# A change to a kernel

A Trainium2 kernel in raw Bass. Each change is traced through the code before it is run; then its result is given, and at the end why.

## The inputs

From the reference program:

~~~python
D_MODEL = 1024
BATCH = 1
SEQ = 256
DEPTH = 2
DEC_BATCH = 8
DEC_SEQ = 8
PAST_LEN = 2048
PAGE_SIZE = 128
N_A_LAYERS = DEPTH // 2
N_B_LAYERS = DEPTH - N_A_LAYERS
FFN_DIM = 2816
GDN_HEADS = 8
GDN_DK = 128
GDN_DV = 128
GDN_QK_DIM = GDN_HEADS * GDN_DK
GDN_V_DIM = GDN_HEADS * GDN_DV
GDN_CONV_DIM = 2 * GDN_QK_DIM + GDN_V_DIM
GDN_IN_DIM = GDN_CONV_DIM + GDN_V_DIM + 2 * GDN_HEADS
CONV_W = 4
GDN_CHUNK = 64
MLA_HEADS = 8
Q_LORA = 512
KV_LORA = 256
NOPE_DIM = 128
ROPE_DIM = 64
V_HEAD_DIM = 128
QK_HEAD_DIM = NOPE_DIM + ROPE_DIM
ROPE_THETA = 10000.0
Q_BLOCK = 128
EPS = 1e-6
kernel_name = "yoco_gdn_mla_macaron_decode_step"
~~~

The reference program's inputs, by name, type and shape:

~~~text
x_prompt: float32 [1, 256, 1024]
x_sample: float32 [8, 8, 1024]
state_gdn: float32 [1, 8, 8, 128, 128]
state_conv: float32 [1, 8, 3, 3072]
cache_ckv: float32 [160, 128, 256]
cache_kpe: float32 [160, 128, 64]
page_table: int32 [8, 16]
norm_pre: float32 [2, 3, 1024]
norm_post: float32 [2, 3, 1024]
ffn_in: float32 [2, 2, 1024, 5632]
ffn_out: float32 [2, 2, 2816, 1024]
gdn_w_in: float32 [1, 1024, 4112]
gdn_conv_w: float32 [1, 4, 3072]
gdn_dt_bias: float32 [1, 8]
gdn_a_log: float32 [1, 8]
gdn_norm: float32 [1, 128]
gdn_w_out: float32 [1, 1024, 1024]
mla_kvin_norm: float32 [1024]
mla_w_dkv: float32 [1024, 320]
mla_kv_norm: float32 [256]
mla_w_uk: float32 [256, 1024]
mla_w_uv: float32 [256, 1024]
mla_w_dq: float32 [1, 1024, 512]
mla_q_norm: float32 [1, 512]
mla_w_uq: float32 [1, 512, 1536]
mla_w_o: float32 [1, 1024, 1024]
~~~

## The kernel

This version passes the check below. Parts that the changes do not touch are left out, as marked.

~~~python
from contextlib import ExitStack
import numpy as np
import concourse.bass as bass
from concourse import mybir
from concourse.alu_op_type import AluOpType as ALU
ACT = mybir.ActivationFunctionType
AX = mybir.AxisListType
F32 = mybir.dt.float32
F32R = mybir.dt.float32r
I32 = mybir.dt.int32
P = 128
D_MODEL, SEQ, DEC_B, DEC_S = 1024, 256, 8, 8
FFN_DIM, HEADS, CONV_W = 2816, 8, 4
PAST, PAGE, KV_LORA, ROPE, NOPE, Q_LORA = 2048, 128, 256, 64, 128, 512
NSMP = DEC_B * DEC_S
TOK = SEQ + NSMP
# ... lines 17 to 20 left out
SCALE = (NOPE + ROPE) ** -0.5
NPAGES = DEC_B * (PAST // PAGE)
SEQ_PAGES = PAST // PAGE
NLEV = 7
PADW = SEQ + 3 + DEC_B * (DEC_S + 3)
# ... lines 26 to 34 left out
CONSTS = [("ident", P), ("mask_p", P), ("mask_s", NSMP), ("level", NLEV * P), ("reset", TOK),
          ("cos", TOK), ("sin", TOK), ("rot", P), ("own", DEC_B), ("causal", P), ("smask", DEC_B // 2 * NSMP), ("pick", 4 * HEADS)]
# ... lines 37 to 46 left out
def constants():
    c = np.zeros((P, CW), np.float32)
    def put(name, a):
        c[:a.shape[0], COFF[name]:COFF[name] + a.shape[1]] = a
    j, i = np.arange(P)[:, None], np.arange(P)[None, :]
    put("ident", np.eye(P, dtype=np.float32))
    put("mask_p", (j <= i).astype(np.float32))
    js, is_ = np.arange(NSMP)[:, None], np.arange(NSMP)[None, :]
    same = js // DEC_S == is_ // DEC_S
    put("mask_s", (same & (js <= is_)).astype(np.float32))
    lev = [((j // (2 * s) == i // (2 * s)) & (j % (2 * s) < s) & (i % (2 * s) >= s)) for s in 2 ** np.arange(NLEV)]
    put("level", np.concatenate(lev, 1).astype(np.float32))
    reset = np.ones(TOK, np.float32)
    reset[[0, P] + list(range(SEQ, TOK, DEC_S))] = 0
    put("reset", np.tile(reset, (HEADS, 1)))
    half = ROPE // 2
    inv = np.float32(10000.0) ** (-np.arange(half, dtype=np.float32) / np.float32(half))
    pos = np.concatenate([np.arange(SEQ), np.tile(PAST + np.arange(DEC_S), DEC_B)]).astype(np.float32)
    ang = (inv[:, None] * pos[None, :]).astype(np.float32)
    put("cos", np.tile(np.cos(ang), (4, 1)))
    put("sin", np.tile(np.sin(ang), (4, 1)))
    r = np.zeros((P, P), np.float32)
    for o in (0, ROPE):
# ... lines 70 to 73 left out
    pick = np.zeros((P, 4 * HEADS), np.float32)
    pick[:, 2 * HEADS - 1] = 1
    put("pick", pick)
    put("own", (np.arange(NSMP)[:, None] // DEC_S == np.arange(DEC_B)[None, :]).astype(np.float32))
    put("causal", np.where(i <= j, 0.0, NEG).astype(np.float32))
    key, t = np.arange(NSMP), np.arange(DEC_S)
    ok = (key[None, None, None, :] // DEC_S == np.arange(DEC_B)[:, None, None, None]) \
        & (key[None, None, None, :] % DEC_S <= t[None, None, :, None])
    ok = np.broadcast_to(ok, (DEC_B, HEADS, DEC_S, NSMP)).reshape(DEC_B // 2, P, NSMP).transpose(1, 0, 2)
    put("smask", np.where(ok, 0.0, NEG).astype(np.float32).reshape(P, -1))
    return c
def build(nc, io):
    ctx = ExitStack()
    with ctx:
        def sb(name, shape, dt=F32, where=ctx):
            return where.enter_context(nc.sbuf_tensor(name, shape, dt))
        def sem(name):
            return ctx.enter_context(nc.semaphore(name))
# ... lines 92 to 111 left out
        kpeT = sb("kpeT", [ROPE, TOK])
        ctok = sb("ctok", [P, 3, KV_LORA])
        pages = sb("pages", [1, NPAGES], I32)
        ident = con[:, 0:P]
# ... lines 116 to 130 left out
        H2 = 2 * KT * TOK
        AW = 27672
        arena = sb("arena", [P, AW], F32, s2)
        s2.close()
        s3 = ExitStack()
        h_plain = sb("h_plain", [P, H2], F32, s3)
        ol_hi = sb("ol_hi", [P, 2 * HEADS, TOK], F32R, s3)
        ol_lo = sb("ol_lo", [P, 2 * HEADS, TOK], F32R, s3)
        marena = sb("marena", [P, AW - H2 - 2 * 2 * HEADS * TOK], F32, s3)
        s3.close()
        ctx.enter_context(nc.sbuf_tensor("arena_end", [P, AW], F32))
        psum = ctx.enter_context(nc.psum_tensor("psum", [P, 8, 512], F32))
        bank = [psum[:, i, :] for i in range(8)]
# ... lines 144 to 160 left out
        def load_chunk(sp, c0, pair=0):
            c = c0 + 2 * pair
            if c0 >= 2:
                sp.wait_ge(lo_ready, c - 1)
            sp.dma_start(raw[c0 % 2][:, :], io["wts"][bass.ds(c, 1), :, :].rearrange("a p n -> p (a n)")) \
              .then_inc(raw_landed[c0 % 2], 16)
        def split_hi(act, c0, pair=0):
# ... lines 168 to 172 left out
            act.activation(w_hi[c0 % 2][:, :], raw[c0 % 2][:, :], ACT.Copy).then_inc(hi_ready, 1)
        def split_lo(eng, c0, pair=0):
            if isinstance(pair, int) and c0 + 2 * pair >= NCHUNK:
                return
            eng.wait_ge(hi_ready, c0 + 2 * pair + 1)
            eng.wait_ge(lo_ready, c0 + 2 * pair)
            eng.tensor_tensor(w_lo[c0 % 2][:, :], raw[c0 % 2][:, :], w_hi[c0 % 2][:, :].bitcast(F32),
# ... lines 180 to 369 left out
        def ffn_pe(pe, f, stat_q=None, late=None):
# ... lines 371 to 391 left out
            def down(c0, k, pair=0, **kw):
                srcs = [(hid_hi[:, bass.ds(k + q, 1), :].rearrange("p a t -> p (a t)"),
                         hid_lo[:, bass.ds(k + q, 1), :].rearrange("p a t -> p (a t)")) for q in range(2)]
# ... lines 395 to 405 left out
        def ffn_act(act, f):
            c = BASE[f"ffn{f}"]
            def tile(i, c0, t, pair=0, j=0):
# ... lines 409 to 416 left out
                act.activation(hid_hi[:, bass.ds(t, 1), :].rearrange("p a t -> p (a t)"), f_h[i][:, :], ACT.Copy) \
# ... lines 418 to 428 left out
        def ffn_dve(dve, f):
            c = BASE[f"ffn{f}"]
            def tile(i, c0, t, pair=0):
# ... lines 432 to 439 left out
                one = lambda a: a[:, bass.ds(t, 1), :].rearrange("p a t -> p (a t)")
# ... lines 441 to 461 left out
        A_Q = H2
# ... lines 463 to 466 left out
        hist = arena[:, A_HIST:A_HIST + 24 * DEC_B * 3].rearrange("p (t b c) -> p t b c", t=24, b=DEC_B)
        A_CB = A_HIST + 24 * DEC_B * 3
# ... lines 469 to 473 left out
        assert A_X + GT <= AW
        B_OFF = [A_CB + i * CONVN for i in range(4)] + [A_HIST] + [A_X + i * CONVN for i in range(3)]
        assert A_HIST + CONVN <= A_CB and A_X + 3 * CONVN <= AW
# ... lines 477 to 480 left out
        row = lambda n: y[0:HEADS, n, :]
        def at(off, n, parts=P):
# ... lines 483 to 487 left out
        VX = [at(o, DEC_B * P, NSMP).rearrange("p (b v) -> p b v", b=DEC_B) for o in (GT, A_X)]
# ... lines 489 to 492 left out
        S0 = at(A_PRE, G * DEC_B * P).rearrange("p (h b v) -> p h b v", h=G, b=DEC_B)
# ... lines 494 to 500 left out
        assert A_HIST + 4 * G * P + G * NSMP + NG * G * 9 <= A_COL
# ... lines 502 to 511 left out
        UT = [(0, P), (P, P), (SEQ, NSMP)]
# ... lines 513 to 539 left out
        def gdn_in_pe(pe):
# ... lines 541 to 554 left out
            for k, r in enumerate([b_row, row(6), row(7), g_row]):
                for u, (t0, n) in enumerate(UT):
                    last = pe.matmul(bank[5][0:n, (k * 3 + u) * 8:(k * 3 + u) * 8 + 8], r[:, t0:t0 + n],
                                     ident[0:HEADS, 0:HEADS], start=True, stop=True)
# ... lines 559 to 566 left out
        def gdn_in_act(act):
# ... lines 568 to 587 left out
            def chunk(i, t, c0, pair):
                for n in range(2):
                    act.wait_ge(pre_ready, 2 * (t + n + 1))
                    act.wait_ge(qkv_ready, 2 * (t + n) + 2)
                    one = pre[:, bass.ds(t + n, 1), 0:CONVN].rearrange("p a n -> p (a n)")
                    w0 = par[:, bass.ds(POFF["conv"] + CONV_W * (t + n), 1)]
# ... lines 594 to 611 left out
        def gdn_in_dve(dve):
# ... lines 613 to 615 left out
            pv = pre[:, :, 3 + SEQ:PADW].rearrange("p t (b c) -> p t b c", b=DEC_B)
# ... lines 617 to 643 left out
            to_last(SEQ, DEC_B, DEC_S)
# ... lines 645 to 647 left out
            def front(i, t, c0, pair=0):
                dve.wait_ge(chunk_done, c0 + 2 * pair + 1)
                for n in range(2):
                    b = bank[2 * (c0 % 2) + n]
                    one = pre[:, bass.ds(t + n, 1), :].rearrange("p a n -> p (a n)")
                    dve.tensor_tensor(one[:, 3:3 + SEQ], b[:, 0:SEQ], r_pre[:, 0:SEQ], ALU.mult).then_inc(pre_ready, 1)
                    dve.tensor_tensor(one[:, 3 + SEQ:].rearrange("p (b c) -> p b c", b=DEC_B)[:, :, 3:],
                                      b[:, SEQ:TOK].rearrange("p (b c) -> p b c", b=DEC_B),
                                      r_pre[:, SEQ:TOK].rearrange("p (b c) -> p b c", b=DEC_B), ALU.mult) \
                       .then_inc(pre_ready, 1)
                for w in range(1, CONV_W):
                    for n in range(2):
# ... lines 660 to 663 left out
                        one = pre[:, bass.ds(t + n, 1), w:w + CONVN].rearrange("p a n -> p (a n)")
                        dve.scalar_tensor_tensor(out=cb[2 * i + n], in0=one,
                                                 scalar=par[:, bass.ds(POFF["conv"] + CONV_W * (t + n) + w, 1)],
                                                 in1=cb[2 * i + n], op0=ALU.mult, op1=ALU.add).then_inc(conv_step, 1)
            def silu(i, t):
                for n in range(2):
                    c, e = C_OFF[2 * i + n], E_OFF[2 * i + n]
                    dve.wait_ge(sig_ready, t + n + 1)
                    one = qkvz[:, bass.ds(t + n, 1), :].rearrange("p a n -> p (a n)")
                    dve.tensor_tensor(one[:, 0:SEQ], arena[:, c:c + SEQ], arena[:, e:e + SEQ], ALU.mult).then_inc(qkv_ready, 1)
                    smp = lambda o: arena[:, o + SEQ + 3:o + SEQ + 3 + DEC_B * (DEC_S + 3)] \
                        .rearrange("p (b c) -> p b c", b=DEC_B)[:, :, 0:DEC_S]
                    dve.tensor_tensor(one[:, SEQ:TOK].rearrange("p (b c) -> p b c", b=DEC_B), smp(c), smp(e), ALU.mult) \
# ... lines 677 to 703 left out
        def gdn_in_pool(pool):
# ... lines 705 to 710 left out
            pool.tensor_copy(pack[:, :, 0, :], pre[:, :, SEQ:SEQ + 3]).then_inc(packed, 1)
            pv = pre[:, :, 3 + SEQ:PADW].rearrange("p t (b c) -> p t b c", b=DEC_B)
            pool.tensor_copy(pack[:, :, 1:9, :], pv[:, :, :, DEC_S:DEC_S + 3]).then_inc(packed, 1)
            pool.wait_ge(packed, 2)
            pool.dma_start(io["conv_t"], arena[:, A_PACK:A_PACK + 24 * 27]).then_inc(pack_out, 16)
            pool.wait_ge(qkv_ready, QK0 + 48)
            pool.dma_start(at(A_PRE, G * DEC_B * P), io["s0"][0]).then_inc(s0_landed, 16)
# ... lines 718 to 721 left out
        def qk_pe(pe, z):
# ... lines 723 to 731 left out
            else:
                pe.wait_ge(qk_r, 1)
                for t in range(8 * (z - 2), 8 * (z - 2) + 8):
# ... lines 735 to 738 left out
                    pe.matmul(bank[5 + t % 3][:, 0:TOK], ident[0:NQK, t:t + 1].to_broadcast([NQK, P]), q_row,
# ... lines 740 to 761 left out
        def core_pe(pe, g):
# ... lines 763 to 776 left out
            for i in range(G):
                pick = ident[0:HEADS, G * g + i:G * g + i + 1].to_broadcast([HEADS, P])
# ... lines 779 to 791 left out
            for u, (t0, n) in enumerate(UT):
                if u > 0:
                    pe.wait_ge(ltqt_ready, 6 * g + 2 * u)
                for i in range(G):
                    pe.transpose(bank[TKB[u][0]][0:n, i * P:(i + 1) * P], k(i, u), ident)
                for i in range(G):
                    last = pe.transpose(bank[TKB[u][1]][0:n, i * P:(i + 1) * P], v(i, u), ident)
# ... lines 799 to 807 left out
            def transpose_p(lv, u):
                n = UT[u][1]
                pe.wait_ge(pq_ready, pq_at(g, lv, u))
                for i in range(G):
                    last = pe.transpose(ebank(u)[:, i * n:(i + 1) * n], U(PM, i, u), ident[0:n, 0:n])
                last.then_inc(q_done, 1)
            for lv in range(NLEV + 1):
                for u in range(3):
                    n = UT[u][1]
                    if (lv, u) in SI:
# ... lines 818 to 820 left out
                        for i in range(G):
                            rhs = ident[0:n, 0:n] if lv == 0 else U(PM, i, u)
# ... lines 823 to 860 left out
            for i in range(G):
                for b in range(DEC_B):
                    tb = slice(b * DEC_S, (b + 1) * DEC_S)
                    pe.matmul(so[:, i, :, tb], S0[:, i, b, :], NQ(g)[:, i, :, tb], start=(i == 0 and b == 0),
                              stop=False, skip_group_check=True)
                last = pe.matmul(so[:, i, 0, :], VB[2][0:NSMP, i, :], U(QM, i, 2), start=False, stop=False,
                                 skip_group_check=True)
# ... lines 868 to 874 left out
            for i in range(G):
                last = pe.transpose(bank[7][0:NSMP, i * P:(i + 1) * P], VNT[:, i, :], ident)
# ... lines 877 to 885 left out
            for i in range(G):
                last = pe.matmul(so[:, i, 1, :], VN2[:, i, :], U(QT, i, 2), start=False, stop=True, skip_group_check=True)
# ... lines 888 to 890 left out
            for i in range(G):
# ... lines 892 to 897 left out
                if i == 2:
                    pe.wait_ge(o_r, g + 1)
                    pe.wait_ge(e_dve, NE_DVE * g + 6)
                    for n in range(G):
                        pe.matmul(bank[OWB[n]][:, 0:TOK], ident[0:G, n:n + 1].to_broadcast([G, P]), o_row,
# ... lines 903 to 910 left out
        def core_act(act, g):
# ... lines 912 to 915 left out
            act.activation(DT[:, :, 0:SEQ], DT[:, :, 0:SEQ], ACT.Exp).then_inc(dt_exp, 1)
            act.activation(DT[0:NSMP, :, SEQ:TOK], DT[0:NSMP, :, SEQ:TOK], ACT.Exp).then_inc(dt_exp, 1)
            act.wait_ge(qg_ready, 2 * G * (g + 1))
            act.wait_ge(pad_ready, g + 1)
            for lv in range(1, NLEV + 1):
                for u in range(3):
                    t0, n = UT[u]
                    if (lv, u) in XI:
                        act.wait_ge(x_done, NST * g + SI[(lv, u)] + 1)
                        src = bank[3 * u][:, 0:512] if u < 2 else bank[6][0:NSMP, 0:G * NSMP]
                        act.activation(XM[0:n, :, t0:t0 + n], src.rearrange("p (h n) -> p h n", h=G), ACT.Copy) \
                           .then_inc(x_taken, 1)
                    if (lv - 1, u) in XI:
                        act.wait_ge(q_done, len(XS) * g + XI[(lv - 1, u)] + 1)
                        src = bank[3 * u + 2][:, 0:512] if u < 2 else bank[7][0:NSMP, G * NSMP:2 * G * NSMP]
                        act.activation(QM[0:n, :, t0:t0 + n], src.rearrange("p (h n) -> p h n", h=G), ACT.Copy) \
# ... lines 932 to 934 left out
            act.activation(NW1, e(0, P), ACT.Copy).then_inc(e_act, 1)
            act.wait_ge(e_pe, NE_PE * g + 3)
            act.activation(NQ(g)[:, :, 0, :], e(2, NSMP), ACT.Copy).then_inc(e_act, 1)
            act.wait_ge(e_pe, NE_PE * g + 4)
            act.activation(S1, e(3, P), ACT.Copy).then_inc(e_act, 1)
            act.wait_ge(e_pe, NE_PE * g + 6)
            act.activation(VNT, bank[6][:, :].rearrange("p (h w n) -> p h w n", h=G, w=2)[:, :, 0, :], ACT.Copy) \
# ... lines 942 to 946 left out
        def core_dve(dve, g):
# ... lines 948 to 979 left out
            dve.tensor_copy(EGL[:, g, :, :], EG[:, :, SEQ - 1:TOK:DEC_S]).then_inc(pad_ready, 1)
        def core_dve2(dve, g):
            for lv, u in STEPS:
# ... lines 983 to 987 left out
                if lv == 0:
                    idb = ident[0:n, 0:n].unsqueeze(1).to_broadcast([n, G, n])
# ... lines 990 to 999 left out
            hs = slice(G * g, G * g + G)
# ... lines 1001 to 1009 left out
            dve.tensor_copy(y[:, hs, P:SEQ], e(1, P)).then_inc(e_dve, 1)
# ... lines 1011 to 1015 left out
            dve.tensor_copy(y[:, hs, SEQ:TOK], bank[6][:, :].rearrange("p (h w n) -> p h w n", h=G, w=2)[:, :, 1, :]) \
# ... lines 1017 to 1019 left out
            def spread(i):
# ... lines 1021 to 1023 left out
                dve.tensor_tensor(VX[i % 2], VN2[:, i, :].unsqueeze(1).to_broadcast([NSMP, DEC_B, P]),
                                  cc("own", DEC_B, NSMP).unsqueeze(2).to_broadcast([NSMP, DEC_B, P]), ALU.mult) \
# ... lines 1026 to 1054 left out
        def core_dve_qg(dve, g):
            dve.wait_ge(eg_ready, G * (g + 1))
            dve.wait_ge(tk_done, 3 * (g + 1))
            for i in range(G):
                dve.tensor_tensor(QG1(g)[:, i, :], qkvz[:, G * g + i, P:SEQ], EG[:, i, P:SEQ], ALU.mult).then_inc(qg_ready, 1)
                dve.tensor_tensor(NQ(g)[:, i, 1, :], qkvz[:, G * g + i, SEQ:TOK], EG[:, i, SEQ:TOK], ALU.mult) \
                   .then_inc(qg_ready, 1)
        def core_pool(pool, g):
# ... lines 1063 to 1079 left out
            for i in range(G):
                pool.tensor_tensor(S0[:, i, :, :], S0[:, i, :, :],
                                   EGL[:, g, i, 1:9].unsqueeze(2).to_broadcast([P, DEC_B, P]), ALU.mult).then_inc(s0_decayed, 1)
            pool.wait_ge(st_out, G * (g + 1))
            pool.dma_start(io["sgp"][g], at(G * P, G * P)).then_inc(sp_out, 16)
            pool.wait_ge(s0_ready, 2 * G * (g + 1))
            pool.dma_start(io["sgs"][g], at(A_PRE, G * DEC_B * P)).then_inc(ss_out, 16)
            if g + 1 < NG:
                pool.wait_ge(ss_out, 16 * (g + 1))
                pool.dma_start(at(A_PRE, G * DEC_B * P), io["s0"][g + 1]).then_inc(s0_landed, 16)
# ... lines 1090 to 1092 left out
        def gout_act(act):
# ... lines 1094 to 1096 left out
            for h in range(HEADS):
                act.activation(h_hi[:, h, :], y[:, h, :], ACT.Copy).then_inc(oh_ready, 1)
# ... lines 1099 to 1112 left out
        kp_raw, kp_c, kp_s = (y[0:ROPE, n, :] for n in range(3))
# ... lines 1114 to 1116 left out
        def kv_pe_late(pe):
# ... lines 1118 to 1121 left out
            pe.matmul(bank[5][0:ROPE, 0:TOK], con[0:ROPE, COFF["rot"]:COFF["rot"] + ROPE], kp_raw, start=True, stop=True) \
# ... lines 1123 to 1137 left out
        def kv_dve(dve):
# ... lines 1139 to 1147 left out
            dve.tensor_tensor(kp_raw, bank[7][0:ROPE, 0:TOK], r_pre[0:ROPE, :], ALU.mult).then_inc(kv_taken, 1)
# ... lines 1149 to 1151 left out
            dve.tensor_tensor(kp_c, kp_raw, cc("cos", TOK, ROPE), ALU.mult).then_inc(kv_step, 1)
            split_lo(dve, c + 3)
            dve.wait_ge(latent_r, 1)
            for ct in range(2):
                dve.scalar_tensor_tensor(out=ckvT[:, ct, :], in0=ckvT[:, ct, :], scalar=pp("kvn", ct), in1=r_post[:, :],
                                         op0=ALU.mult, op1=ALU.mult).then_inc(kv_ready, 1)
            dve.wait_ge(kv_rot, 1)
            dve.tensor_tensor(kp_s, bank[5][0:ROPE, 0:TOK], cc("sin", TOK, ROPE), ALU.mult).then_inc(kv_step, 1)
            dve.wait_ge(kv_step, 2)
            dve.tensor_tensor(kpeT[:, :], kp_c, kp_s, ALU.add).then_inc(kv_ready, 1)
        def kv_pool(pool):
            pool.wait_ge(kv_ready, 3)
            pool.dma_start(io["ckv_t"], ckvT[:, :, :]).then_inc(kv_out, 16)
            pool.dma_start(io["kpe_t"], kpeT[:, :]).then_inc(kv_out, 16)
        NP = DEC_B // 2
# ... lines 1167 to 1185 stand in the diff
        ptn = raw[RT][0:NSMP, 512:512 + NP * P].rearrange("p (b q) -> p b q", b=NP)
        osb = raw[RT][:, 1024:1024 + KV_LORA]
        ps_ = [yflat[:, i * 256:(i + 1) * 256] for i in range(4)]
        pt_ = [yflat[:, 1024 + i * 256:1024 + (i + 1) * 256].rearrange("p (k q) -> p k q", k=2) for i in range(2)]
        pbuf = [yflat[:, 1536 + i * 512:1536 + (i + 1) * 512] for i in range(2)]
        pst = ssx
        sn = r_post[:, 0:NP * NSMP]
# ... lines 1193 to 1200 stand in the diff
             "qpe_ready", "qnope_hi", "qnope_lo", "uk_done", "qlat_ready", "ctok_t", "ctok_ready"))
        (ps_done, ps_masked, ps_max, ps_exp, ps_norm, pt_done, pt_taken, po_done, po_hi, po_lo) = (sem(n) for n in (
            "ps_done", "ps_masked", "ps_max", "ps_exp", "ps_norm", "pt_done", "pt_taken", "po_done", "po_hi", "po_lo"))
        (q_packed, n_scores, n_stat, n_exp, n_tr, n_trt, n_pv, n_acc) = (sem(n) for n in (
            "q_packed", "new_scores", "new_stat", "new_exp", "new_transposed", "new_t_taken", "new_values",
            "new_acc"))
        (s_done, s_mx, s_exp, s_alpha, s_tr, s_trt, c_tr, c_dve, c_act, pv_page, s_l, s_o, s_nrm, s_ot, s_hi, s_lo) = (
            sem(n) for n in ("scores_done", "unit_max", "numerators", "unit_alpha", "num_transposed", "num_t_taken",
                             "page_transposed", "plain_dve", "plain_act", "values_page", "denominator", "values_merged",
                             "out_normed", "out_transposed", "out_hi", "out_lo"))
        qlat0_ready = sem("qlat0_ready")
        uv_done = sem("uv_done")
        PU = [(h, qt) for h in range(HEADS) for qt in range(2)]
        def mla_q_pe(pe):
            c = BASE["dq"]
            dense_pair(pe, c, [bank[0][:, 0:TOK], bank[1][:, 0:TOK]], [bank[2][:, 0:TOK], bank[3][:, 0:TOK]], 5 * KT, 4)
            for u, (t0, n) in enumerate(UT):
                b = bank[6] if u < 2 else bank[7]
                for ct in range(2):
                    o = (u % 2) * 256 + ct * P
                    last = pe.transpose(b[0:n, o:o + P], ckvT[:, ct, t0:t0 + n], ident)
# ... lines 1222 to 1259 left out
        def mla_q_act(act):
# ... lines 1261 to 1270 left out
            for t in range(4):
                act.wait_ge(dq_n, t + 1)
                act.activation(ol_hi[:, 8 + t, :], qd[:, t, :], ACT.Copy).then_inc(qn_hi, 1)
            c = BASE["uq"]
            for half_ in range(2):
                act.wait_ge(chunk_done, c + 1 + half_)
                for n in range(4):
                    act.activation(ol_hi[:, 4 * half_ + n, :], bank[4 * half_ + n][:, 0:TOK], ACT.Copy).then_inc(qnh, 1)
                split_hi(act, c + 2 + half_)
            act.wait_ge(chunk_done, c + 3)
            for n in range(4):
                act.activation(y[:, n, :], bank[n][:, 0:TOK], ACT.Copy).then_inc(qp_taken, 1)
            split_hi(act, c + 4)
            for h in range(HEADS):
                act.wait_ge(uk_done, 2 * h + 1)
                act.activation(qlat[:, 0, h, :], bank[(2 * h + 4) % 8][:, 0:TOK], ACT.Copy).then_inc(qlat0_ready, 1)
            split_hi(act, BASE["uk"] + 2)
        def mla_q_dve(dve):
# ... lines 1289 to 1330 left out
            for h in range(HEADS):
# ... lines 1332 to 1338 left out
                rows = slice(ROPE * q, ROPE * q + ROPE)
                dve.wait_ge(qp_step, 4 + n + 1)
                dve.tensor_tensor(qpe[:, h, :], y[rows, 4 + n, :], y[rows, n, :], ALU.add).then_inc(qpe_ready, 1)
            split_lo(dve, BASE["uk"] + 2)
        S_BANK, PS_BANK, PP_BANK, PO_BANK, T_BANK, V_BANK, C_BANK = 0, 1, 2, 3, 4, 5, (6, 7)
        NU = len(PU)
        def p_scores_pe(pe, n):
            h, qt = PU[n]
            nk, qs = (qt + 1) * P, slice(qt * P, (qt + 1) * P)
# ... lines 1348 to 1352 left out
            pe.matmul(o, qpe[:, h, qs], kpeT[:, 0:nk], start=False, stop=True).then_inc(ps_done, 1)
        def p_numerators_pe(pe, m):
# ... lines 1355 to 1358 left out
            for kt in range(qt + 1):
                last = pe.transpose(bank[PP_BANK][:, kt * P:(kt + 1) * P], ps_[m % 4][:, kt * P:(kt + 1) * P], ident)
# ... lines 1361 to 1378 left out
        def p_transposed_act(act, m):
# ... lines 1380 to 1383 left out
            act.activation(pt_[m % 2][:, 0:qt + 1, :],
                           bank[PP_BANK][:, 0:(qt + 1) * P].rearrange("p (k q) -> p k q", k=qt + 1), ACT.Copy) \
               .then_inc(pt_taken, 1)
        def p_high_act(act, m):
            h, qt = PU[m]
            act.wait_ge(po_done, m + 1)
            act.activation(ol_hi[:, 2 * h:2 * h + 2, qt * P:(qt + 1) * P],
                           bank[PO_BANK][:, 0:2 * P].rearrange("p (c q) -> p c q", c=2), ACT.Copy).then_inc(po_hi, 1)
# ... lines 1392 to 1419 left out
        def new_scores_pe(pe):
            pe.wait_ge(q_packed, 4)
            ks = slice(SEQ, TOK)
            for p in range(NP):
                o = bank[V_BANK][:, p * NSMP:(p + 1) * NSMP]
                pe.matmul(o, qpk[:, 0, p, :], ckvT[:, 0, ks], start=True, stop=False)
                pe.matmul(o, qpk[:, 1, p, :], ckvT[:, 1, ks], start=False, stop=False)
                last = pe.matmul(o, qpk[0:ROPE, 2, p, :], kpeT[:, ks], start=False, stop=True)
            last.then_inc(n_scores, 1)
        def new_values_pe(pe):
            pe.wait_ge(n_exp, NP)
            for p in range(NP):
                last = pe.transpose(bank[T_BANK][0:NSMP, p * P:(p + 1) * P], sn[:, p * NSMP:(p + 1) * NSMP], ident)
            last.then_inc(n_tr, 1)
            pe.wait_ge(n_trt, 1)
            for p in range(NP):
# ... lines 1436 to 1440 left out
        def new_exp_act(act):
            act.wait_ge(n_stat, 3)
            for p in range(NP):
                act.activation(sn[:, p * NSMP:(p + 1) * NSMP], sn[:, p * NSMP:(p + 1) * NSMP], ACT.Exp, scale=SCALE,
                               bias=nst(1, p), accum_out=nst(2, p)).then_inc(n_exp, 1)
        def new_transposed_act(act):
            act.wait_ge(n_tr, 1)
            act.wait_ge(lo_ready, BASE["uk"] + 3)
            act.activation(ptn, bank[T_BANK][0:NSMP, 0:NP * P].rearrange("p (b q) -> p b q", b=NP), ACT.Copy) \
               .then_inc(n_trt, 1)
        def new_mask_dve(dve):
            dve.wait_ge(n_scores, 1)
            dve.tensor_tensor(sn, bank[V_BANK][:, 0:NP * NSMP], cc("smask", NP * NSMP), ALU.add).then_inc(n_stat, 1)
            dve.wait_ge(n_stat, 1)
            dve.tensor_reduce(nst(0, 0, NP), sn.rearrange("p (b k) -> p b k", b=NP), AX.X, ALU.max).then_inc(n_stat, 1)
            dve.wait_ge(n_stat, 2)
            dve.tensor_scalar(nst(1, 0, NP), nst(0, 0, NP), -SCALE, None, ALU.mult).then_inc(n_stat, 1)
        def new_acc_dve(dve):
            for p in range(NP):
                b = PO_BANK if p < 2 else V_BANK
                dve.wait_ge(n_pv, p // 2 + 1)
# ... lines 1462 to 1479 stand in the diff
            pe.wait_ge(s_trt, i) if i else pe.wait_ge(n_trt, 1)
            for g in range(QP):
                last = pe.transpose(bank[T_BANK][:, g * P:(g + 1) * P], pbuf[i % 2][:, g * P:(g + 1) * P], ident)
            last.then_inc(s_tr, 1)
        def page_plain_pe(pe, i, g):
            if g == 0:
                pe.wait_ge(c_dve, 2 * i) if i else None
                if i and i % NQT == 1 and i > NQT:
                    pe.wait_ge(s_lo, 2 * (i // NQT))
            elif g == 1:
                pe.wait_ge(c_act, 2 * i) if i else None
            elif g == 2:
                pe.wait_ge(c_dve, 2 * i + 1)
            else:
                pe.wait_ge(c_act, 2 * i + 1)
# ... lines 1495 to 1501 stand in the diff
            pe.wait_ge(c_dve, 2 * (i + 1))
            pe.wait_ge(c_act, 2 * (i + 1))
            pe.wait_ge(s_o, i) if i else pe.wait_ge(n_acc, NP)
            for g in range(QP):
                for s in range(2):
                    rows = slice(s * NSMP, (s + 1) * NSMP)
                    last = pe.matmul(bank[V_BANK][rows, 0:KV_LORA], pts[:, g, rows], plain[:, g, s, :],
                                     start=(g == 0), stop=(g == QP - 1))
                last.then_inc(pv_page, 1)
        def outputs_pe(pe, p):
            pe.wait_ge(s_nrm, 2 * (p + 1))
            pe.wait_ge(c_dve, min(2 * NUN, 2 * (NQT * (p + 1) + 1)))
            for ct in range(2):
                last = pe.transpose(bank[C_BANK[0]][:, ct * P:(ct + 1) * P], osb[:, ct * P:(ct + 1) * P], ident)
            last.then_inc(s_ot, 1)
        def attention_pe(pe):
            pe.wait_ge(qlat_ready, 2 * HEADS)
            pe.wait_ge(qpe_ready, HEADS)
            for n in range(NUN + 2):
# ... lines 1521 to 1523 left out
                if n < NUN:
                    scores_pe(pe, n)
                if 1 <= n <= NUN:
                    numerators_pe(pe, n - 1)
                if n < NUN:
                    page_plain_pe(pe, n, 0)
                    page_plain_pe(pe, n, 1)
                if 1 <= n <= NUN:
# ... lines 1532 to 1534 left out
                if n < NUN:
# ... lines 1536 to 1543 left out
                if n and n % NQT == 0 and n <= NUN:
                    outputs_pe(pe, n // NQT - 1)
        def attention_act(act):
            def numerators(i):
# ... lines 1548 to 1552 left out
                old = ust(i - 1, 1) if i % NQT else nst(0, i // NQT)
                act.activation(ust(i, 4), old, ACT.Exp, scale=SCALE, bias=ust(i, 2)).then_inc(s_alpha, 1)
            def transposed(i):
                act.wait_ge(s_tr, i + 1)
                act.wait_ge(pv_page, QP * i) if i else act.wait_ge(lo_ready, BASE["uk"] + 3)
                act.activation(pts, bank[T_BANK][:, :].rearrange("p (g q) -> p g q", g=QP), ACT.Copy).then_inc(s_trt, 1)
            def copy_plain(i, g):
                act.wait_ge(c_tr, QP * i + g + 1)
                if i:
                    act.wait_ge(pv_page, QP * (i - 1) + g + 1)
                act.activation(plain[:, g, :, :], bank[C_BANK[g % 2]][:, :].rearrange("p (s c) -> p s c", s=2), ACT.Copy) \
                   .then_inc(c_act, 1)
            def high(p):
                act.wait_ge(s_ot, p + 1)
                for c in range(2):
                    act.activation(olv(ol_hi, p, c), obank(c), ACT.Copy).then_inc(s_hi, 1)
            pack_act(act)
            for n in range(NUN + 2):
                if n == 0:
                    new_exp_act(act)
                if 1 <= n <= NUN:
                    transposed(n - 1)
                if n < NUN:
                    numerators(n)
                    copy_plain(n, 1)
                if n < NU:
                    p_exp_act(act, n)
                if n < NUN:
                    copy_plain(n, 3)
                if 1 <= n <= NU:
                    p_transposed_act(act, n - 1)
                if n >= 2:
                    p_high_act(act, n - 2)
                if n == 0:
                    new_transposed_act(act)
                if n and n % NQT == 0 and n <= NUN:
                    high(n // NQT - 1)
        def olv(a, p, c):
            t0 = SEQ + 2 * DEC_S * p
            return a[:, c:2 * HEADS:2, t0:t0 + 2 * DEC_S].rearrange("p h (s t) -> p s h t", s=2)
        def obank(c):
            return bank[C_BANK[0]][:, c * P:(c + 1) * P].rearrange("p (s h t) -> p s h t", s=2, h=HEADS)
        def attention_dve(dve):
            def row_max(i):
                dve.wait_ge(s_done, i + 1)
                dve.tensor_reduce(ust(i, 0), bank[S_BANK][:, :], AX.X, ALU.max).then_inc(s_mx, 1)
                dve.wait_ge(s_mx, 3 * i + 1)
                old = ust(i - 1, 1) if i % NQT else nst(0, i // NQT)
                dve.tensor_tensor(ust(i, 1), ust(i, 0), old, ALU.max).then_inc(s_mx, 1)
                dve.wait_ge(s_mx, 3 * i + 2)
                dve.tensor_scalar(ust(i, 2), ust(i, 1), -SCALE, None, ALU.mult).then_inc(s_mx, 1)
            def copy_plain(i, g):
                dve.wait_ge(c_tr, QP * i + g + 1)
                if i:
                    dve.wait_ge(pv_page, QP * (i - 1) + g + 1)
                dve.tensor_copy(plain[:, g, :, :], bank[C_BANK[g % 2]][:, :].rearrange("p (s c) -> p s c", s=2)) \
                   .then_inc(c_dve, 1)
            def merge(i):
                p = i // NQT
                dve.wait_ge(s_alpha, i + 1)
                if i % NQT:
                    dve.wait_ge(s_l, i)
                old = ust(i - 1, 5) if i % NQT else nst(2, p)
                dve.scalar_tensor_tensor(out=ust(i, 5), in0=old, scalar=ust(i, 4), in1=ust(i, 3), op0=ALU.mult, op1=ALU.add) \
                   .then_inc(s_l, 1)
                dve.wait_ge(pv_page, QP * (i + 1))
                dve.wait_ge(s_o, i) if i % NQT else dve.wait_ge(n_acc, NP)
                dve.scalar_tensor_tensor(out=oacc[p], in0=oacc[p], scalar=ust(i, 4), in1=bank[V_BANK][:, 0:KV_LORA],
                                         op0=ALU.mult, op1=ALU.add).then_inc(s_o, 1)
            def norm(p):
                i = NQT * p + NQT - 1
# ... lines 1624 to 1636 left out
            for n in range(NUN + 3):
# ... lines 1638 to 1640 left out
                if n < NUN:
# ... lines 1642 to 1646 left out
                if n < NUN:
                    copy_plain(n, 0)
                if 1 <= n <= NUN:
                    merge(n - 1)
                    if n % NQT == 0:
                        norm(n // NQT - 1)
                if 1 <= n < NU:
                    p_mask_dve(dve, n)
                if n < NUN:
# ... lines 1656 to 1660 left out
                if n and n % NQT == 0 and n <= NUN:
                    low(n // NQT - 1)
        def qpk_dst(c):
            return qpk[:, c, :, :].rearrange("p b (s h t) -> p (b s) h t", s=2, h=HEADS)
        def qlat_smp(c):
            return qlat[:, c, :, SEQ:TOK].rearrange("p h (b t) -> p b h t", b=DEC_B)
        def pack_pool(pool):
            pool.wait_ge(lo_ready, BASE["uk"] + 2)
            pool.wait_ge(qlat_ready, 2 * HEADS)
            pool.tensor_copy(qpk_dst(0), qlat_smp(0)).then_inc(q_packed, 1)
        def pack_dve(dve):
            dve.wait_ge(lo_ready, BASE["uk"] + 2)
            dve.wait_ge(qlat_ready, 2 * HEADS)
            dve.tensor_copy(qpk_dst(1), qlat_smp(1)).then_inc(q_packed, 1)
        def pack_act(act):
# ... lines 1676 to 1704 stand in the diff
            pe.wait_ge(lo_ready, c + 1)
            pe.wait_ge(s_lo, 2 * NP)
            pe.wait_ge(po_lo, NU)
            for h in range(HEADS):
                o = bank[h][:, 0:TOK]
                for ct in range(2):
                    t = 2 * h + ct
                    pe.matmul(o, wtile(w_hi, c, t), ol_hi[:, t, :], start=(ct == 0), stop=False)
                    pe.matmul(o, wtile(w_hi, c, t), ol_lo[:, t, :], start=False, stop=False)
                    last = pe.matmul(o, wtile(w_lo, c, t), ol_hi[:, t, :], start=False, stop=(ct == 1))
                last.then_inc(uv_done if h < HEADS - 1 else chunk_done, 1)
        def uv_act(act):
            for h in range(HEADS):
                if h < HEADS - 1:
                    act.wait_ge(uv_done, h + 1)
                else:
                    act.wait_ge(chunk_done, BASE["uv"] + 1)
                act.activation(h_hi[:, h, :], bank[h][:, 0:TOK], ACT.Copy).then_inc(oh_ready, 1)
# ... lines 1723 to 1740 left out
            rsqrt_act(act, bank[0][:, 0:TOK], STATS[f"post{s}"], r_post[:, :], 1 / D_MODEL, rpost_ready)
        def rpre_act(act, p):
            st = STATS[f"pre{p}"]
            rsqrt_act(act, bank[4][:, 0:TOK], st, r_pre[:, :], 1 / D_MODEL, rpre_ready)
        block = ctx.enter_context(nc.Block())
        @block.sync
        def _(sp):
            sp.dma_start(x[:, :, :], io["x_t"]).then_inc(x_landed, 16)
            sp.dma_start(par[:, :], io["params"]).then_inc(x_landed, 16)
            load_chunk(sp, 0)
            load_chunk(sp, 1)
            sp.dma_start(con[:, :], io["consts"]).then_inc(con_landed, 16)
            sp.dma_start(pages[:, :], io["page_table"]).then_inc(con_landed, 16)
            with sp.Fori(0, (BASE["uk"] - 1) // 2) as j:
                for i in range(2):
# ... lines 1756 to 1770 stand in the diff
            sp.wait_ge(pv_page, QP * NUN)
            sp.wait_ge(s_ot, NP)
            load_chunk(sp, BASE["uk"] + 4)
            c = BASE["uk"] + 5
            with sp.Fori(0, (NCHUNK - c) // 2) as j:
                for i in range(2):
                    load_chunk(sp, c + i, j)
            for m in range(0, KT, 2):
                sp.wait_ge(x_ready, 5 * KT + m + 2)
                sp.dma_start(io["y_t"][:, m:m + 2, :], x[:, m:m + 2, :]).then_inc(out_done, 16)
            sp.wait_ge(out_done, 16 * (KT // 2))
        @block.gpsimd
        def _(pool):
            pool.memset(ones[:, :], 1.0).then_inc(ones_set, 1)
            pool.memset(epsc[:, :], EPS).then_inc(ones_set, 1)
            pool.memset(onec[:, :], 1.0).then_inc(ones_set, 1)
            ffn_pool(pool, 0)
            pool.wait_ge(chunk_done, BASE["gates"])
            pool.dma_start(arena[:, A_HIST:A_HIST + 24 * DEC_B * 3], io["hist"]).then_inc(s0_landed, 16)
            gdn_in_pool(pool)
            for g in range(NG):
                core_pool(pool, g)
            ffn_pool(pool, 1)
            kv_pool(pool)
# ... lines 1795 to 1808 stand in the diff
            pool.wait_ge(pack_out, 16)
            pool.wait_ge(kv_out, 32)
        @block.scalar
        def _(act):
            nc.scalar.preload_act_table_set("natural_log_exp_and_others")
            act.wait_ge(x_landed, 32)
            first_pre_act(act)
            act.wait_ge(ones_set, 3)
            rpre_act(act, 0)
            ffn_act(act, 0)
            stage_act(act, 0, BASE["gates"] - 1, half(0))
            pre_act(act, 1, 1, gpre(1), q=1)
            rpre_act(act, 1)
            gdn_in_act(act)
            for g in range(NG):
# ... lines 1824 to 1916 left out
def tiles_in(w, k):
    n = w.shape[1] // P
    t = w.reshape(k, P, n, P).transpose(1, 2, 0, 3).reshape(P, n * k, P)
    return t.reshape(P, -1, 16, P).transpose(1, 0, 2, 3)
def tiles_out(w):
    k = w.shape[0] // P
    return w.reshape(k // 2, 2, P, KT, P).transpose(0, 2, 3, 1, 4).reshape(k // 2, P, 16, P)
def pack_weights(i):
    out = {}
    for f, (l, a) in enumerate([(0, 0), (0, 1), (1, 0), (1, 1)]):
        w = i["ffn_in"][l, a].reshape(D_MODEL, 2, HT, P).transpose(0, 2, 1, 3).reshape(D_MODEL, 2 * FFN_DIM)
        out[f"ffn{f}"] = np.concatenate([tiles_in(w, KT), tiles_out(i["ffn_out"][l, a])])
    w = i["gdn_w_in"][0]
    n = 4 * D_MODEL
    gates = np.zeros((D_MODEL, 2 * P), np.float32)
# ... lines 1932 to 1937 left out
    kv = np.zeros((D_MODEL, 4 * P), np.float32)
    kv[:, 0:KV_LORA + ROPE] = i["mla_w_dkv"]
    out["kv"] = tiles_in(kv, KT)
    out["dq"] = tiles_in(i["mla_w_dq"][0], KT)
    uq = i["mla_w_uq"][0].reshape(Q_LORA, HEADS, NOPE + ROPE)
    pe_cols = uq[:, :, NOPE:].reshape(Q_LORA, HEADS * ROPE)
    out["uq"] = tiles_in(np.concatenate([uq[:, :, :NOPE].reshape(Q_LORA, HEADS * NOPE), pe_cols], 1), Q_LORA // P)
    uk = i["mla_w_uk"].reshape(2, P, HEADS, NOPE)
    out["uk"] = uk.transpose(3, 2, 0, 1).reshape(1, P, 16, P)
    uv = i["mla_w_uv"].reshape(2, P, HEADS, P)
    out["uv"] = uv.transpose(1, 2, 0, 3).reshape(1, P, 16, P)
    out["mla_out"] = tiles_out(i["mla_w_o"][0])
    return np.ascontiguousarray(np.concatenate([out[name] for name, _ in PARTS])).reshape(NCHUNK, P, CHUNK)
def pack_params(i):
    out = np.zeros((P, PW), np.float32)
    def put(name, a):
        out[:a.shape[0], POFF[name]:POFF[name] + a.shape[1]] = a
    col = lambda v: v.reshape(-1, P).T
    put("pre", col(i["norm_pre"].reshape(-1)))
    put("post", col(i["norm_post"].reshape(-1)))
# ... lines 1958 to 1961 left out
    put("conv", i["gdn_conv_w"][0].reshape(CONV_W, 24, P).transpose(2, 1, 0).reshape(P, -1))
    put("dt", i["gdn_dt_bias"][0][:, None])
    put("alog", i["gdn_a_log"][0][:, None])
    return out
def kernel(**inputs):
    import concourse.bacc as bacc
    from concourse.bass_utils import run_bass_kernel_spmd
    i = {k: np.asarray(v) for k, v in inputs.items()}
    feature_major = lambda a: np.ascontiguousarray(a.T.reshape(-1, P, a.shape[0]).transpose(1, 0, 2))
    xs = np.concatenate([i["x_prompt"].reshape(SEQ, D_MODEL), i["x_sample"].reshape(NSMP, D_MODEL)])
    arrays = {
        "x_t": feature_major(xs),
        "wts": pack_weights(i),
        "params": pack_params(i),
        "consts": constants(),
        "hist": i["state_conv"][0].transpose(2, 0, 1).reshape(24, P, DEC_B, 3).transpose(1, 0, 2, 3).reshape(P, -1),
# ... lines 1978 to 1985 stand in the diff
    io = {n: nc.dram_tensor(n, a.shape, mybir.dt.from_np(a.dtype), kind="ExternalInput").ap() for n, a in arrays.items()}
    io["n_phys"] = n_phys
    outs = {"ckv_t": (P, 2, TOK), "kpe_t": (ROPE, TOK), "y_t": (P, KT, TOK), "conv_t": (P, 24 * 27), "sgp": (2, P, 4 * P), "sgs": (2, P, 4 * DEC_B * P)}
    for n, shape in outs.items():
        io[n] = nc.dram_tensor(n, shape, F32, kind="ExternalOutput").ap()
    build(nc, io)
    r = run_bass_kernel_spmd(nc, [arrays], core_ids=[0]).results[0]
    y_t = r["y_t"].transpose(2, 1, 0).reshape(TOK, D_MODEL)
    conv = r["conv_t"].reshape(P, 24, 9, 3).transpose(2, 3, 1, 0).reshape(9, 3, 24 * P)
    sgp = r["sgp"].reshape(2, P, 4, P).transpose(0, 2, 1, 3).reshape(1, 1, HEADS, P, P)
    sgs = r["sgs"].reshape(2, P, 4, DEC_B, P).transpose(3, 0, 2, 1, 4).reshape(1, DEC_B, HEADS, P, P)
    ckv = r["ckv_t"].transpose(2, 1, 0).reshape(TOK, KV_LORA)
    kpe = r["kpe_t"].T
    new = lambda a: (a[:SEQ].reshape(1, SEQ, -1), a[SEQ:].reshape(DEC_B, DEC_S, -1))
    (yp, ys), (cp, cs), (kp, ks) = new(y_t), new(ckv), new(kpe)
    return yp, ys, sgp, conv[None, 0:1], cp, kp, sgs, conv[None, 1:], cs, ks
~~~

## The check

Each version is built for the chip and then run in the instruction-level simulator with its race detector on. The run must end, and the outputs must be finite and agree with the reference within bounds. A version can fail by a data race, a semaphore race, a deadlock, NaN or inf, wrong values, a read of memory that it has not written, or a refusal by the build. The simulator fills memory that was never written with NaN and refuses most reads of bytes that still belong to an earlier tile. The race detector takes semaphore waits and drains, with what follows from them, as order. Queue order serves between TensorE's matmuls and transposes, except in the row-tile case below; on another engine it does not order a compute instruction's write after an earlier compute instruction's read, whatever the distance. It also counts as data races, when nothing orders them, two engines on one PSUM bank and 32-partition quadrant, reads included; two matmuls from different row tiles of one tiling mode into one bank and quadrant; and two Pool instructions in which different Q7 cores both read or both write the same 16 partitions, the cores being counted from each operand's start partition. A wait on an engine's compute instruction covers its earlier compute instructions. Most reads of SBUF or PSUM bytes last written under another tensor's name are refused, padding included.

## Change 1, to the kernel above

~~~diff
--- before.py
+++ after.py
@@ -1167,19 +1167,21 @@
         QP = 4
         NQT = SEQ_PAGES // QP
         NUN = NP * NQT
-        UW, KW = QP * 2 * 2 * P, QP * P
+        HP = PAGE // 2
+        PGW = 2 * P + HP
+        UW = QP * 2 * PGW
+        CW_ = QP * 2 * 2 * P
         NTS = 3
         qlat = marena[:, 0:16 * TOK].rearrange("p (c h t) -> p c h t", c=2, h=HEADS)
         o_ = 16 * TOK
-        uoff = [h_plain[:, 0:UW + KW], h_plain[:, UW + KW:2 * (UW + KW)], marena[:, o_:o_ + UW + KW]]
-        tslot = [u[:, 0:UW].rearrange("p (g s w n) -> p g s w n", g=QP, s=2, w=2) for u in uoff]
-        kslot = [u[:, UW:UW + KW].rearrange("p (g n) -> p g n", g=QP) for u in uoff]
+        uoff = [h_plain[:, 0:UW], h_plain[:, UW:2 * UW], marena[:, o_:o_ + UW]]
+        slot = [u.rearrange("p (g s n) -> p g s n", g=QP, s=2) for u in uoff]
         qd = marena[:, o_:o_ + 4 * TOK].rearrange("p (t n) -> p t n", t=4)
-        o_ += UW + KW
-        plain = marena[:, o_:o_ + UW].rearrange("p (g s c) -> p g s c", g=QP, s=2)
         o_ += UW
+        plain = marena[:, o_:o_ + CW_].rearrange("p (g s c) -> p g s c", g=QP, s=2)
+        o_ += CW_
         qpe = marena[0:ROPE, o_:o_ + HEADS * TOK].rearrange("p (h t) -> p h t", h=HEADS)
-        assert 2 * (UW + KW) <= H2 and o_ + HEADS * TOK <= AW - H2 - 2 * 2 * HEADS * TOK
+        assert 2 * UW <= H2 and o_ + HEADS * TOK <= AW - H2 - 2 * 2 * HEADS * TOK
         RQ, RT = (BASE["uk"] + 1) % 2, BASE["uk"] % 2
         qpk = raw[RQ][:, 0:3 * NP * P].rearrange("p (c b q) -> p c b q", c=3, b=NP)
         pts = raw[RT][:, 0:QP * P].rearrange("p (g q) -> p g q", g=QP)
@@ -1193,8 +1195,8 @@
         oacc = [sqx[p][:, 0:KV_LORA] for p in range(NP)]
         ust = lambda i, j: lnv[:, 8 * i + j:8 * i + j + 1]
         nst = lambda j, p=0, n=1: lnv[:, 128 + 4 * j + p:128 + 4 * j + p + n]
-        tland = [sem(f"tland{i}") for i in range(NTS)]
-        kland = [sem(f"kland{i}") for i in range(NTS)]
+        aland = [sem(f"aland{i}") for i in range(NTS)]
+        bland = [sem(f"bland{i}") for i in range(NTS)]
         (dq_taken, dq_sq, dq_sum, dq_n, qn_hi, qn_lo, qp_taken, qp_rot, qp_step, qpe_ready, qnh, qnl, uk_done,
          qlat_ready, ctok_t, ctok_ready) = (sem(n) for n in (
              "dq_taken", "dq_sq", "dq_sum", "dq_n", "qn_hi", "qn_lo", "qp_taken", "qp_rot", "qp_step",
@@ -1462,18 +1464,21 @@
                 dve.tensor_copy(oacc[p], bank[b][:, (p % 2) * KV_LORA:(p % 2 + 1) * KV_LORA]).then_inc(n_acc, 1)
         def scores_pe(pe, i):
             p = i // NQT
-            t, k = tslot[i % NTS], kslot[i % NTS]
-            pe.wait_ge(tland[i % NTS], 16 * 2 * QP * (i // NTS + 1))
-            pe.wait_ge(kland[i % NTS], 16 * 2 * QP * (i // NTS + 1))
+            t = slot[i % NTS]
+            pe.wait_ge(aland[i % NTS], 16 * QP * (i // NTS + 1))
+            pe.wait_ge(bland[i % NTS], 16 * QP * (i // NTS + 1))
             if i >= 1:
                 pe.wait_ge(s_exp, i)
             o = [bank[S_BANK][s * NSMP:(s + 1) * NSMP, :].rearrange("p (g n) -> p g n", g=QP) for s in range(2)]
             for w in range(2):
                 for s in range(2):
-                    pe.matmul(o[s], qpk[:, w, p, s * NSMP:(s + 1) * NSMP], t[:, :, s, w, :], start=(w == 0), stop=False)
-            for s in range(2):
-                rows = slice(s * ROPE, (s + 1) * ROPE)
-                last = pe.matmul(o[s], qpk[rows, 2, p, s * NSMP:(s + 1) * NSMP], k[rows, :, :], start=False, stop=True)
+                    pe.matmul(o[s], qpk[:, w, p, s * NSMP:(s + 1) * NSMP], t[:, :, s, w * P:(w + 1) * P],
+                              start=(w == 0), stop=False, skip_group_check=True)
+                for s in range(2):
+                    f = (s + w) % 2
+                    rows = slice(f * ROPE, (f + 1) * ROPE)
+                    last = pe.matmul(o[s][:, :, f * HP:(f + 1) * HP], qpk[rows, 2, p, s * NSMP:(s + 1) * NSMP],
+                                     t[rows, :, s, 2 * P:PGW], start=False, stop=(w == 1), skip_group_check=True)
             last.then_inc(s_done, 1)
         def numerators_pe(pe, i):
             pe.wait_ge(s_exp, i + 1)
@@ -1495,7 +1500,7 @@
             for s in range(2):
                 for w in range(2):
                     o = (2 * s + w) * P
-                    last = pe.transpose(bank[C_BANK[g % 2]][:, o:o + P], tslot[i % NTS][:, g, s, w, :], ident)
+                    last = pe.transpose(bank[C_BANK[g % 2]][:, o:o + P], slot[i % NTS][:, g, s, w * P:(w + 1) * P], ident)
             last.then_inc(c_tr, 1)
         def values_pe(pe, i):
             pe.wait_ge(s_trt, i + 1)
@@ -1676,29 +1681,18 @@
             act.wait_ge(lo_ready, BASE["uk"] + 2)
             act.wait_ge(qpe_ready, HEADS)
             act.activation(qpk_dst(2)[0:ROPE], qpe[:, :, SEQ:TOK].rearrange("p h (b t) -> p b h t", b=DEC_B), ACT.Copy)                .then_inc(q_packed, 1)
-            act.activation(qpk[ROPE:P, 2, :, NSMP:P].rearrange("p b (h t) -> p b h t", h=HEADS),
-                           qpe[:, :, SEQ:TOK].rearrange("p h (b s t) -> p s b h t", b=NP, s=2)[:, 1], ACT.Copy)                .then_inc(q_packed, 1)
+            act.activation(qpk_dst(2)[ROPE:P], qpe[:, :, SEQ:TOK].rearrange("p h (b t) -> p b h t", b=DEC_B), ACT.Copy) \
+               .then_inc(q_packed, 1)
         def page_of(eng, b, n):
             return eng.value_load(pages[0:1, SEQ_PAGES * b + n:SEQ_PAGES * b + n + 1], min_val=0, max_val=io["n_phys"] - 1)
-        def pages_c(sp, i):
+        def load_pages(eng, s, land, i):
             p, q = i // NQT, i % NQT
             if i >= NTS:
-                sp.wait_ge(c_tr, QP * (i - NTS + 1))
+                eng.wait_ge(c_tr, QP * (i - NTS + 1))
             for g in range(QP):
-                for s in range(2):
-                    n = page_of(sp, 2 * p + s, QP * q + g)
-                    sp.dma_start(tslot[i % NTS][:, g, s, :, :], io["cache_t"][bass.ds(n, 1), :, :, :].rearrange("a p w n -> p (a w) n")) \
-                      .then_inc(tland[i % NTS], 16)
-        def pages_k(pool, i):
-            p, q = i // NQT, i % NQT
-            if i >= NTS:
-                pool.wait_ge(s_done, i - NTS + 1)
-            for g in range(QP):
-                for s in range(2):
-                    n = page_of(pool, 2 * p + s, QP * q + g)
-                    pool.dma_start(kslot[i % NTS][s * ROPE:(s + 1) * ROPE, g, :],
-                                   io["cache_k"][bass.ds(n, 1), :, :].rearrange("a p n -> p (a n)")) \
-                        .then_inc(kland[i % NTS], 16)
+                n = page_of(eng, 2 * p + s, QP * q + g)
+                eng.dma_start(slot[i % NTS][:, g, s, :], io["cache_t"][bass.ds(n, 1), :, :].rearrange("a p n -> p (a n)")) \
+                   .then_inc(land[i % NTS], 16)
         def uv_pe(pe):
             c = BASE["uv"]
             pe.wait_ge(hi_ready, c + 1)
@@ -1756,15 +1750,15 @@
                     load_chunk(sp, 2 + i, j)
             sp.wait_ge(con_landed, 32)
             sp.wait_ge(chunk_done, BASE["dq"] + 2)
-            pages_c(sp, 0)
-            pages_c(sp, 1)
+            load_pages(sp, 0, aland, 0)
+            load_pages(sp, 0, aland, 1)
             load_chunk(sp, BASE["uk"] + 1)
             sp.wait_ge(qn_hi, 4)
             sp.wait_ge(qn_lo, 4)
-            pages_c(sp, 2)
+            load_pages(sp, 0, aland, 2)
             load_chunk(sp, BASE["uk"] + 2)
             for i in range(NTS, NUN):
-                pages_c(sp, i)
+                load_pages(sp, 0, aland, i)
             sp.wait_ge(n_scores, 1)
             sp.wait_ge(s_done, NUN)
             load_chunk(sp, BASE["uk"] + 3)
@@ -1795,14 +1789,14 @@
             ffn_pool(pool, 2)
             pool.wait_ge(con_landed, 32)
             pool.wait_ge(chunk_done, BASE["dq"] + 2)
-            pages_k(pool, 0)
-            pages_k(pool, 1)
+            load_pages(pool, 1, bland, 0)
+            load_pages(pool, 1, bland, 1)
             pool.wait_ge(qn_hi, 4)
             pool.wait_ge(qn_lo, 4)
-            pages_k(pool, 2)
+            load_pages(pool, 1, bland, 2)
             pack_pool(pool)
             for i in range(NTS, NUN):
-                pages_k(pool, i)
+                load_pages(pool, 1, bland, i)
             ffn_pool(pool, 3)
             pool.wait_ge(ss_out, 16 * NG)
             pool.wait_ge(sp_out, 16 * NG)
@@ -1978,8 +1972,12 @@
         "s0": i["state_gdn"][0].reshape(DEC_B, 2, 4, P, P).transpose(1, 3, 2, 0, 4).reshape(2, P, -1),
     }
     n_phys = i["cache_ckv"].shape[0]
-    arrays["cache_t"] = i["cache_ckv"].reshape(n_phys, PAGE, 2, P).transpose(0, 3, 2, 1)
-    arrays["cache_k"] = i["cache_kpe"].transpose(0, 2, 1)
+    cache_t = np.zeros((n_phys, P, 2 * P + PAGE // 2), np.float32)
+    cache_t[:, :, 0:2 * P] = i["cache_ckv"].reshape(n_phys, PAGE, 2, P).transpose(0, 3, 2, 1).reshape(n_phys, P, 2 * P)
+    for f in range(2):
+        cache_t[:, f * ROPE:(f + 1) * ROPE, 2 * P:] = \
+            i["cache_kpe"][:, f * (PAGE // 2):(f + 1) * (PAGE // 2), :].transpose(0, 2, 1)
+    arrays["cache_t"] = cache_t
     arrays["page_table"] = i["page_table"].reshape(1, NPAGES)
     arrays = {n: np.ascontiguousarray(a) for n, a in arrays.items()}
     nc = bacc.Bacc("TRN2", target_bir_lowering=False, num_devices=1)
~~~

### Trace

1. The diff in order.
 - Layout: `UW`/`KW` become `HP=64`, `PGW=320`, `UW=2560`, `CW_=2048`. `tslot` and `kslot` become one `slot` (g, s, n=320); `plain` and `qpe` follow it.
 - Semaphores `tland`/`kland` become `aland`/`bland`.
 - `scores_pe`: new waits. The rope matmuls move inside the `w` loop, use half-page columns and both row halves, into `S_BANK` 0.
 - `page_plain_pe`: transposes read `slot`.
 - `pack_act`: the second copy fills all of `qpk[64:128, 2]`.
 - `pages_c`/`pages_k` become `load_pages`: SP loads s=0, Pool loads s=1.
 - Host: `cache_t` is (n_phys, 128, 320) and `cache_k` goes.

2. Space and offsets. Before, a slot was 2048 + 512 = 2560 columns; now it is 4·2·320 = 2560. The two `h_plain` slots fill 5120 = H2 = 2·8·320. Slot 2 begins at `o_` = 5120 in `marena`, `plain` at 7680 and `qpe` at 9728, all as before. The total does not move.

3. DMA shapes. `slot[:, g, s, :]` is [128, 320]. The source `cache_t[ds(n,1)]`, rearranged `a p n -> p (a n)`, is [128, 320]. The last dimension is contiguous and partitions come from dim 0. Page indices: s=0 takes batch 2p and s=1 takes 2p+1, with page 4q+g. Both engines together name all eight (g, s) pairs, so every byte of the slot is filled under the same tensor name that PE reads.

4. Do the waits count what is issued? Unit 0 puts four DMAs on `aland[0]` (64) and four on `bland[0]` (64). PE waits for 16·4·1 = 64 on each. Unit 3 uses the same pair and the wait is 128; unit 15 (NUN = 4·4 = 16) is use 6 of slot 0, giving 384. Could unit 3's increments satisfy unit 0's wait? They are issued only after `c_tr >= 4`, and those transposes follow PE's wait for 64. All DMAs must have landed for the full value, so no partial count passes.

5. Slot reuse. The old Pool loader waited on `s_done`; that wait is gone. Does `c_tr >= QP*(i-NTS+1)` protect the rope columns from being overwritten while the score matmuls read them? In `attention_pe`, `scores_pe(pe, n)` precedes `page_plain_pe(pe, n, 0)`. A wait on a transpose of unit 0 covers earlier PE instructions, scores included. For i=3 the wait is 4, all four pages of unit 0; for i=15 it is 52, through unit 12. Both SP and Pool carry this wait, so the lost one is replaced by a stronger one.

6. First writes by Pool into columns that SP used to write. Slots 0 and 1 follow `chunk_done >= dq+2` on both engines, by which the dq matmuls that read the old `h` are finished. Slot 2 overlays `qd` (columns 5120 to 6400), and Pool's s=1 part now enters it, e.g. 5440 to 5760. Pool has `qn_hi >= 4` and `qn_lo >= 4` before `load_pages(pool, 1, bland, 2)`, covering the final reads of `qd`. The intermediate square reads are in left-out lines; the normalisation before `qn_hi` consumes their result. SP also passes a `lo_ready` wait through `load_chunk`, but that concerns weights. Nothing printed leaves Pool short.

7. Deadlock. Pool reaches `pack_pool` after units 0 to 2 and before it waits on `c_tr` for unit 3. PE needs `q_packed` and units 0 to 2 only. SP issues chunks `uk+1` and `uk+2` at the same places. No cycle forms.

8. `qpk`. The new copy writes `qpk_dst(2)[ROPE:P]`, shape [64, 8, 8, 8], from `qpe` rearranged to [64, 8, 8, 8]. It reads partitions 0 to 63 and writes 64 to 127, as the removed copy did. The raw buffer RQ is free after `lo_ready >= uk+2`, which ACT waits for. `q_packed` still totals 4 (Pool, DVE, ACT twice), and `new_scores_pe` waits for 4. Columns s=0 of rows 64 to 127, formerly unwritten, are now filled, as the w=1 matmul requires.

9. Values. Host rows f·64+r, column 256+c hold rope dimension r of token f·64+c. The matmul takes rows f·64 onward of query and key and writes `o[s][:, :, f*64:(f+1)*64]`. s=0: f=0 at w=0, f=1 at w=1. s=1: f=1, then f=0. Each half is added exactly once. Output and moving operand are both [64, 4, 64]. The score columns remain in token order, so softmax and values match the plain pages.

10. Accumulation bits. At w=0 the full matmul for s=0 starts quadrants 0 and 1 over all 512 columns; s=1 starts quadrants 2 and 3. The ropes come later with `start=False`, so bits are set and they add. No start follows them. Columns 0 to 63 for s=0 never see `stop=True`; does a read of them fail? The Trainium skill's PSUM page says `last_mm` has no observable effect, and `skip_group_check=True` is given on all of them. The read is ordered by `s_done`.

11. Row tiles. The rope matmuls use K=64 at rows 0 or 64. Into quadrants 0 and 1 go: full K=128 (w=0), rows 0 to 63, full K=128 (w=1), rows 64 to 127. The two rope matmuls are different row tiles of one mode into the same bank and quadrants. The Trainium skill's PSUM page warns that such writes collide when at once. Are they ordered? Between them stands the K=128 matmul for the same s, which spans all rows, is of another tiling mode and rewrites all 512 columns. Queue order puts it after the first rope and before the second. s=1 has the mirror sequence: rows 64, full, rows 0. Adjacent ropes (s=0 then s=1) hit quadrants 0-1 and 2-3, hence disjoint. Across units, `s_exp` and another full matmul intervene. The order follows through the full matmul, unless the detector judges the row-tile pair alone.

12. Transposes of `slot[:, g, s, w*P:(w+1)*P]` take [128, 128] from landed bytes, in the same s, w order as before into `C_BANK`.

13. Forecast: a pass. The riskiest new access is the second row tile's write to `S_BANK` quadrants already written by the other tile; the interleaved K=128 matmul, `t[:, :, s, w * P:(w + 1) * P]` at w=1, closes it. The remaining risk is a detector that does not chain order through it, which would be a data race.

Verdict before the run: it passes the check (chance of passing: 77 in 100).

### Result

The version failed with a data race.

~~~text
PsumBankConflict: PSUM bank conflict (core 0): PE WRITE(psum) and the earlier PE WRITE(psum) both use PSUM bank 0, partitions 0-31, and nothing orders them: the earlier instruction is PE instruction #6896 and engine PE is only synchronized with PE instructions through #6878. PSUM collision: two Tensor Engine matmuls from different row tiles (stationary operands at SBUF partitions 0 and 64, tiling mode 64x64) write the same PSUM bank quadrant (partitions 0-63 and 0-63) without ordering. The PE array runs different row tiles of one tiling mode concurrently; on trn2 this is NRT error 1004 (PSUM_COLLISION) at 4 or more fp32 columns per matmul and silently wrong sums at 1-2 columns.
Prior Instruction I-10049 :  PE Matmult out=[dt.float32@psum_set:[[4096, 64], [128, 4], [1, 64]]] in=[dt.float32@h_plain_set+256:[[5120, 64], [640, 4], [1, 64]], dt.float32@raw0_set+1024:[[2048, 64], [1, 64]]] start_tensor_calc=False stop_tensor_calc=False tile_size=(64, 64) tile_position=(0, 0) 
Current Instruction I-10053 :  PE Matmult out=[dt.float32@psum_set+64:[[4096, 64], [128, 4], [1, 64]]] in=[dt.float32@h_plain_set+327936:[[5120, 64], [640, 4], [1, 64]], dt.float32@raw0_set+132096:[[2048, 64], [1, 64]]] start_tensor_calc=False stop_tensor_calc=True tile_size=(64, 64) tile_position=(64, 0) 
~~~

## Trying a fix

Step 11 found this pair: I-10049 is the `s=0`, `f=0` rope at position (0, 0), and I-10053 is `f=1` at (64, 0), both in bank 0, partitions 0-63. PE is synchronized only through #6878, so the full matmul between them does not order #6896.

~~~diff
--- before.py
+++ after.py
@@ -1475,4 +1475,6 @@
                     pe.matmul(o[s], qpk[:, w, p, s * NSMP:(s + 1) * NSMP], t[:, :, s, w * P:(w + 1) * P],
                               start=(w == 0), stop=False, skip_group_check=True)
+                if w == 1:
+                    pe.wait_ge(q_packed, 4 + i + 1)
                 for s in range(2):
                     f = (s + w) % 2
@@ -1480,4 +1482,6 @@
                     last = pe.matmul(o[s][:, :, f * HP:(f + 1) * HP], qpk[rows, 2, p, s * NSMP:(s + 1) * NSMP],
                                      t[rows, :, s, 2 * P:PGW], start=False, stop=(w == 1), skip_group_check=True)
+                if w == 0:
+                    last.then_inc(q_packed, 1)
             last.then_inc(s_done, 1)
         def numerators_pe(pe, i):
~~~

The `s=1` rope at `w=0` increments `q_packed`, and PE's wait covers both first ropes before either opposite-tile rope. No semaphore is added. The count is 4 packs plus one per unit; the reuse is sound if `new_scores_pe`, which waits for 4, likely precedes unit 0, as the packed queries require. Between units `s_exp` very likely follows `s_done`. A later fault that the first one hid remains the main risk. Chance of passing: 85 in 100.

The patched version passed the check.

The run confirms that the wait orders both rope pairs, `s=0` and `s=1`, for the check; the patched version was not run on a chip. It cures the fault and keeps the merged page layout; PE now holds the `w=1` ropes until the `w=0` ropes have completed. That `new_scores_pe` precedes unit 0, and that `s_exp` follows `s_done`, were guesses at left-out lines.

## Why change 1 failed

The check grants queue order between TensorE's matmuls and transposes "except in the row-tile case below" and takes waits and drains as order. Before the change, each output half `o[s]` met one row tile in a unit. After it, each half meets both, one in each pass over `w`, with no wait or drain between.

Harm on a chip is unclear. The Trainium skill's PSUM page confirms the collision for simultaneous row tiles, and its TensorE page reports matmuls completing in program order; no run here shows whether a full-height matmul between keeps them apart on a chip.

The trace in hindsight. Step 11 went wrong. It named the exact hazard, then closed it with "Queue order puts it after the first rope and before the second". That assumed that order chains through a K=128 matmul. Step 13 repeats it by saying that the interleaved matmul "closes it", though both steps name a detector that would not accept this as the remaining risk. In the printed loop the waits on `aland`, `bland` and `s_exp` all stand before the first pass, and the only `s_done` increment comes after the second.

Step 11's mirror sequence for `s=1` has the same fault in the other two quadrants, and the one `q_packed` wait in the patched version covers both. The slot, offset and semaphore counts of steps 2, 4 and 5 recount correctly.

To carry over. When a change makes matmuls from different row tiles of one tiling mode, such as stationary rows 0 and 64 here, write one PSUM bank and quadrant, look for a completion wait or a drain that orders each such pair. Do not accept an intervening full-height matmul, or disjoint columns, as that order.
